# A change to a kernel

A Trainium2 kernel in raw Bass for eight cores. Each change is traced through the code before it is run; then its result is given, and at the end why.

## The inputs

From the reference program:

~~~python
D_MODEL = 1024
BATCH = 8
SEQ = 2048
DEPTH = 2
N_MIXERS = 2
N_CONV_LAYERS = (DEPTH + 1) // 2
N_ATTN_LAYERS = DEPTH // 2
CONV_WIDTH = 31
N_HEADS = 8
HEAD_DIM = D_MODEL // N_HEADS
MOBA_BLOCK = 256
MOBA_TOPK = 3
Q_CHUNK = 64
N_GROUPS = 4
EXPERTS_PER_GROUP = 4
N_EXPERTS = N_GROUPS * EXPERTS_PER_GROUP
EXPERT_HIDDEN = 512
EXPERT_TOPK = 2
PLE_DIM = 256
EPS = 1e-6
NEG_INF = -1e30
kernel_name = 'hybrid_conformer_moba_hmoe'
def setup_inputs(seed: int = 0) -> dict:
    key = jax.random.key(seed)
    ks = jax.random.split(key, 26)
    def nrm(k, shape, scale):
        return jax.random.normal(k, shape, jnp.float32) * scale
    def gain(k, shape):
        return 1.0 + 0.05 * jax.random.normal(k, shape, jnp.float32)
    D = D_MODEL
    return {
        'x': nrm(ks[0], (BATCH, SEQ, D), 1.0),
        'p': nrm(ks[1], (DEPTH, BATCH, SEQ, PLE_DIM), 1.0),
        'g_mix': gain(ks[2], (DEPTH, D)),
        'g_ffn': gain(ks[3], (DEPTH, D)),
        'g_ple': gain(ks[4], (DEPTH, D)),
        'conv_w_pw1': nrm(ks[5], (N_CONV_LAYERS, D, 2 * D), D ** -0.5),
        'conv_b_pw1': nrm(ks[6], (N_CONV_LAYERS, 2 * D), 0.02),
        'conv_w_dw': nrm(ks[7], (N_CONV_LAYERS, CONV_WIDTH, D), CONV_WIDTH ** -0.5),
        'conv_b_dw': nrm(ks[8], (N_CONV_LAYERS, D), 0.02),
        'conv_ln_g': gain(ks[9], (N_CONV_LAYERS, D)),
        'conv_ln_b': nrm(ks[10], (N_CONV_LAYERS, D), 0.02),
        'conv_w_pw2': nrm(ks[11], (N_CONV_LAYERS, D, D), D ** -0.5),
        'conv_b_pw2': nrm(ks[12], (N_CONV_LAYERS, D), 0.02),
        'attn_w_qkv': nrm(ks[13], (N_ATTN_LAYERS, D, 3 * D), D ** -0.5),
        'attn_q_gain': gain(ks[14], (N_ATTN_LAYERS, HEAD_DIM)),
        'attn_k_gain': gain(ks[15], (N_ATTN_LAYERS, HEAD_DIM)),
        'attn_w_o': nrm(ks[16], (N_ATTN_LAYERS, D, D), D ** -0.5),
        'moe_w_group': nrm(ks[17], (DEPTH, D, N_GROUPS), D ** -0.5),
        'moe_b_group': nrm(ks[18], (DEPTH, N_GROUPS), 0.01),
        'moe_w_router': nrm(ks[19], (DEPTH, N_GROUPS, D, EXPERTS_PER_GROUP), D ** -0.5),
        'moe_b_router': nrm(ks[20], (DEPTH, N_GROUPS, EXPERTS_PER_GROUP), 0.01),
        'moe_w_gate': nrm(ks[21], (DEPTH, N_EXPERTS, D, EXPERT_HIDDEN), D ** -0.5),
        'moe_w_up': nrm(ks[22], (DEPTH, N_EXPERTS, D, EXPERT_HIDDEN), D ** -0.5),
        'moe_w_down': nrm(ks[23], (DEPTH, N_EXPERTS, EXPERT_HIDDEN, D), EXPERT_HIDDEN ** -0.5),
        'ple_w_gate': nrm(ks[24], (DEPTH, D, D), D ** -0.5),
        'ple_w_proj': nrm(ks[25], (DEPTH, PLE_DIM, D), PLE_DIM ** -0.5),
    }
~~~

## The kernel

This version passes the check below. Parts that the changes do not touch are left out, as marked.

~~~python
from contextlib import ExitStack
import numpy as np
import concourse.bass as bass
import concourse.mybir as mybir
from concourse.bass_utils import run_bass_kernel_spmd
F32 = mybir.dt.float32
BF16 = mybir.dt.bfloat16
I32 = mybir.dt.int32
ESZ = {F32: 4, BF16: 2, I32: 4}
AF = mybir.ActivationFunctionType
ALU = mybir.AluOpType
AX = mybir.AxisListType
D = 1024
S_LEN = 2048
NC8 = 8
NTT = 4
TT = 512
HALO = 30
CAP = 384
XROWS = CAP + 128
NBR = 3
NSP = 2
NROW = 16 * XROWS + 128 * (NSP + 1)
NA = CAP // 128
IX1 = 16 * CAP
NIDX = IX1 + 16 * 128 + 128
PAGE = 4096
SB0 = 16512
SB1 = 229344
NOV = 10
NIN = 4096
NH = 8
HD = 128
NE = 16
EH = 512
PLE = 256
EPS = 1e-6
NCORES = 8
class Sched:
    def __init__(self, nc, ctx):
        self.nc = nc
        self.ctx = ctx
        self.eng = {'pe': nc.tensor, 'act': nc.scalar, 'dve': nc.vector, 'pool': nc.gpsimd, 'sp': nc.sync}
        self.sem = {}
        self.cnt = {}
        self.nsem = 0
        for e in ['pe', 'act', 'dve', 'pool']:
            self._new_sem(e)
        self.seen = {e: {} for e in self.eng}
        self.W = {}
        self.R = {}
        self.pend = {e: [] for e in self.eng}
        self.dma_sems = []
        self.dma_cnt = []
        self.dma_rr = {'hw': 0, 'sw': 0}
        self.dma_pool = {'hw': list(range(0, 8)), 'sw': list(range(8, 32))}
        for i in range(32):
            self.dma_sems.append(ctx.enter_context(nc.semaphore(f"dq{i}")))
# ... lines 59 to 63 left out
        self.nm = 0
    def alloc(self, name, shape, dt, c, top=False):
        n = ESZ[dt]
        for d in shape[1:]:
# ... lines 68 to 85 left out
    def release(self, a, b):
        hs = sorted(self.holes + [(a, b)])
        out = []
        for (x, y) in hs:
            if out and out[-1][1] == x:
                out[-1] = (out[-1][0], y)
            else:
                out.append((x, y))
        self.holes = out
    def _new_sem(self, e):
        self.nsem += 1
        self.sem[e] = self.ctx.enter_context(self.nc.semaphore(f"s_{e}_{self.nsem}"))
        self.cnt[e] = 0
    def regions(self, ap):
# ... lines 100 to 111 left out
        npart = dims[0][1]
        fd = sorted([(abs(s), n) for (s, n) in dims[1:] if n > 1 and s != 0], reverse=True)
        def expand(ds, base, budget):
            if not ds:
# ... lines 116 to 129 left out
        for (a, b) in expand(fd, f0, 32):
            a, b = a * es, b * es
            if base is None:
                out.append((name, p0, p0 + npart, a, b))
                continue
            a += base
            b += base
# ... lines 137 to 142 left out
    def _ov(a, r):
        return a[0] < r[2] and r[1] < a[1] and a[2] < r[4] and r[3] < a[3]
    def _collect(self, engine, ins, outs):
        toks = []
        rin = [r for a in ins for r in ([a] if isinstance(a, tuple) else self.regions(a))]
        rout = [r for a in outs for r in ([a] if isinstance(a, tuple) else self.regions(a))]
        same = engine == 'pe'
        for r in rin:
# ... lines 151 to 178 left out
    def _record(self, tok, rin, rout):
# ... lines 180 to 186 left out
        for r in rout:
# ... lines 188 to 193 left out
            if rl:
                rl[:] = [x for x in rl if not (x[0] >= r[1] and x[1] <= r[2] and x[2] >= r[3] and x[3] <= r[4])]
    def op(self, engine, fn, ins=(), outs=(), inc=True):
        toks, rin, rout = self._collect(engine, ins, outs)
        self._wait(engine, toks)
        ins_obj = fn(self.eng[engine])
        self.nops += 1
        if inc:
            if self.cnt[engine] >= 30000:
                self._new_sem(engine)
            self.cnt[engine] += 1
            ins_obj.then_inc(self.sem[engine], 1)
            tok = (self.sem[engine], self.cnt[engine], engine)
            for (pi, po) in self.pend[engine]:
                self._record(tok, pi, po)
            self.pend[engine] = []
            self._record(tok, rin, rout)
            return tok
        else:
            self.pend[engine].append((rin, rout))
            return None
    def dma(self, queue, out, in_, ins=(), outs=(), out_idx=None, in_idx=None, elem=0, **kw):
        kind = 'sw' if queue == 'pool' else 'hw'
        ind = out_idx is not None or in_idx is not None
        lst = self.dma_pool[kind]
        i = lst[self.dma_rr[kind] % len(lst)]
        self.dma_rr[kind] += 1
        sem = self.dma_sems[i]
        toks, rin, rout = self._collect('dma', [in_] + [a for a in (out_idx, in_idx) if a is not None] + list(ins),
                                        [out] + list(outs))
        if self.dma_cnt[i] > 0:
            toks.append((sem, self.dma_cnt[i], 'dma'))
        self._wait(queue, toks)
        if ind:
            ins_obj = self.eng[queue].indirect_dma_start(
                out, bass.IndirectOffsetOnAxis(out_idx, 0) if out_idx is not None else None,
                in_, bass.IndirectOffsetOnAxis(in_idx, 0) if in_idx is not None else None,
                element_offset=elem)
        else:
            ins_obj = self.eng[queue].dma_start(out=out, in_=in_, **kw)
        self.dma_cnt[i] += 16
        ins_obj.then_inc(sem, 16)
        tok = (sem, self.dma_cnt[i], 'dma')
        self._record(tok, rin, rout)
        return tok
    def wait_tok(self, engine, tok):
        self._wait(engine, [tok])
    def mm(self, out, lhsT, rhs, start, stop, inc=None, **kw):
        inc = True
        return self.op('pe', lambda e: e.matmul(out, lhsT=lhsT, rhs=rhs, start=start, stop=stop, **kw),
                       ins=[lhsT, rhs], outs=[out], inc=inc)
    def transpose(self, out, in_, ident):
        return self.op('pe', lambda e: e.transpose(out, in_, ident), ins=[in_, ident], outs=[out])
    def act(self, out, in_, func, bias=None, scale=None, eng='act'):
        ins = [in_]
        kw = {}
        if bias is not None:
            kw['bias'] = bias
            if not isinstance(bias, (int, float)):
                ins.append(bias)
        if scale is not None:
            kw['scale'] = scale
            if not isinstance(scale, (int, float)):
                ins.append(scale)
        return self.op('act', lambda e: e.activation(out=out, in_=in_, func=func, **kw), ins=ins, outs=[out])
    def tt(self, eng, out, in0, in1, op):
        return self.op(eng, lambda e: e.tensor_tensor(out=out, in0=in0, in1=in1, op=op), ins=[in0, in1], outs=[out])
    def ts(self, eng, out, in0, s1, op0, s2=None, op1=None):
        ins = [in0]
        if not isinstance(s1, (int, float)):
            ins.append(s1)
        if s2 is not None and not isinstance(s2, (int, float)):
            ins.append(s2)
        if op1 is None:
            return self.op(eng, lambda e: e.tensor_scalar(out=out, in0=in0, scalar1=s1, scalar2=None, op0=op0),
                           ins=ins, outs=[out])
        return self.op(eng, lambda e: e.tensor_scalar(out=out, in0=in0, scalar1=s1, scalar2=s2, op0=op0, op1=op1),
                       ins=ins, outs=[out])
    def stt(self, out, in0, scalar, in1, op0, op1):
        ins = [in0, in1]
        if not isinstance(scalar, (int, float)):
            ins.append(scalar)
        return self.op('dve', lambda e: e.scalar_tensor_tensor(out=out, in0=in0, scalar=scalar, in1=in1, op0=op0, op1=op1),
                       ins=ins, outs=[out])
    def copy(self, eng, out, in_):
        if eng == 'act':
            return self.op('act', lambda e: e.copy(out=out, in_=in_), ins=[in_], outs=[out])
        return self.op(eng, lambda e: e.tensor_copy(out=out, in_=in_), ins=[in_], outs=[out])
    def recip(self, out, in_):
        return self.op('dve', lambda e: e.reciprocal(out=out, in_=in_), ins=[in_], outs=[out])
    def reduce(self, out, in_, op):
        return self.op('dve', lambda e: e.tensor_reduce(out=out, in_=in_, axis=AX.X, op=op), ins=[in_], outs=[out])
    def memset(self, eng, ap, val):
        return self.op(eng, lambda e: e.memset(ap, val), ins=[], outs=[ap])
class Packer:
    def __init__(self):
        self.cols = []
        self.off = {}
        self.n = 0
    def add(self, name, arr):
        arr = np.ascontiguousarray(arr, dtype=np.float32)
        assert arr.shape[0] == 128, (name, arr.shape)
        arr = arr.reshape(128, -1)
        self.off[name] = self.n
        self.n += arr.shape[1]
        self.cols.append(arr)
    def build(self):
        return np.ascontiguousarray(np.concatenate(self.cols, axis=1))
def feat_cols(v):
    v = np.asarray(v, dtype=np.float32)
    return v.reshape(-1, 128).T
def prm_layout():
    off = {}
    n = 0
    for name, w in [('g_mix', 16), ('g_ffn', 16), ('g_ple', 16), ('b_pw1', 16), ('b_dwP', 32),
                    ('ln_gP', 32), ('ln_bP', 32), ('b_pw2', 8), ('q_gain', 1), ('k_gain', 1),
                    ('wr0', 160), ('wr1', 160), ('rb0', 20), ('rb1', 20)]:
        off[name] = n
        n += w
    return off, n
def pack_params(inp):
# ... lines 315 to 319 left out
    for nm, key in (('b_dwP', 'conv_b_dw'), ('ln_gP', 'conv_ln_g'), ('ln_bP', 'conv_ln_b')):
        pk.add(nm, np.tile(np.asarray(inp[key][0], dtype=np.float32).reshape(32, 32).T, (4, 1)))
# ... lines 322 to 329 left out
    for l in range(2):
        b = np.concatenate([np.asarray(inp['moe_b_group'][l], dtype=np.float32).reshape(4),
                            np.asarray(inp['moe_b_router'][l], dtype=np.float32).reshape(16)])
        pk.add(f'rb{l}', np.tile(b[None, :], (128, 1)))
# ... lines 334 to 337 left out
def pack_conv(inp):
    wdw = np.asarray(inp['conv_w_dw'][0], dtype=np.float32).reshape(31, 32, 32)
    wsh = np.zeros((4, 32, 32, 9, 4), dtype=np.float32)
    for i in range(4):
        for v in range(9):
            for j in range(4):
                k = 4 * v + i - j - 2
                if 0 <= k <= 30:
                    wsh[i, :, :, v, j] = wdw[k].T
    p = np.arange(128)
    blk = (p[:, None] // 32 == p[None, :] // 32).astype(np.float32)
    m32 = (p[:, None] % 32 == p[None, :] % 32).astype(np.float32)
    return np.ascontiguousarray(np.concatenate([wsh.reshape(128, 32 * 36), blk, m32], axis=1))
def cst_layout():
    off = {}
    n = 0
    for name, w in [('ident', 128), ('tri', 128), ('ab', 8 * 17), ('negm', 64), ('id9', 9), ('colv', 16),
                    ('ecol', 16), ('eid', 16), ('desc', 4), ('ovi', NOV), ('pid', 1)]:
        off[name] = n
        n += w
    return off, n
def make_consts():
    pk = Packer()
    pk.add('ident', np.eye(128, dtype=np.float32))
    p = np.arange(128)[:, None]
    f = np.arange(128)[None, :]
    pk.add('tri', (f >= p).astype(np.float32))
    slopes = np.array([2.0 ** (-(i + 1)) for i in range(8)], dtype=np.float64)
    ab = np.zeros((128, 8, 17), dtype=np.float64)
    for h in range(8):
        for d in range(17):
            ab[:, h, d] = slopes[h] * (np.arange(128) - 128.0 * (d - 1))
    pk.add('ab', ab.reshape(128, 136))
    negm = np.zeros((128, 8, 8), dtype=np.float32)
    for i8 in range(8):
        j = (8 + i8) // 2
        for n in range(8):
            if n >= j:
                negm[:, i8, n] = -1e30
    pk.add('negm', negm.reshape(128, 64))
    id9 = np.zeros((128, 9))
    id9[np.arange(8), np.arange(8)] = 1.0
    pk.add('id9', id9)
    colv = np.zeros((128, 8, 2))
    for h in range(8):
        colv[32 + h, h, :] = 1.0
        colv[64, h, 1] = 128.0 * slopes[h]
    pk.add('colv', colv.reshape(128, 16))
    one = np.ones((128, 1))
    pk.add('ecol', one * (np.arange(16)[None, :] * CAP - 1.0))
    pk.add('eid', one * np.arange(16)[None, :])
    pk.add('desc', one * np.array([[4.0, 3.0, 2.0, 1.0]]))
    pk.add('ovi', one * np.arange(NOV)[None, :])
    pk.add('pid', np.arange(128)[:, None])
    arr = pk.build()
    off, n = cst_layout()
    assert off == pk.off and n == arr.shape[1]
    return arr
def make_rh0():
    slopes = np.array([2.0 ** (-(i + 1)) for i in range(8)])
    rh0 = np.zeros((72, S_LEN), dtype=np.float32)
    rh0[32:40] = -slopes[:, None] * (np.arange(S_LEN) % 256)[None, :]
    rh0[64] = 1.0
    return rh0
def build_program(phases=('A', 'B0', 'C0', 'D', 'B1', 'C1'), debug=False):
    nc = bass.Bass("TRN2", target_bir_lowering=False)
    PO, NPRM = prm_layout()
    CO, NCST = cst_layout()
    def din(name, shape):
        return nc.dram_tensor(name, list(shape), F32, kind="ExternalInput").ap()
    xP = din("xP", [128, NTT, NC8, TT])
    pT = din("pT", [2, PLE, S_LEN])
    prm_d = din("prm", [128, NPRM])
    cst_d = din("cst", [128, NCST])
    cva_d = din("cva", [128, 32 * 36 + 256])
    rh0_d = din("rh0", [72, S_LEN])
    w_pw1 = din("w_pw1", [NC8, 128, 2 * D])
    w_pw2 = din("w_pw2", [128, NC8, D])
    w_qkv = din("w_qkv", [NH, 128, 3 * D])
    w_o = din("w_o", [128, NC8, D])
    w_moe = din("w_moe", [2, NE, 128, 3 * NIN])
    w16 = [nc.dram_tensor(f"w16_{l}", [NE, 128, 3 * NIN], BF16, kind="Internal").ap() for l in range(2)]
    xnd = nc.dram_tensor("xnd", [S_LEN, D], BF16, kind="Internal").ap()
    idxd = nc.dram_tensor("idxd", [NIDX, 1], I32, kind="Internal").ap()
    gpd = nc.dram_tensor("gpd", [NC8, 128, 4, TT], BF16, kind="Internal").ap()
    ysd = nc.dram_tensor("ysd", [NROW, D], F32, kind="Internal").ap()
    w_pg = din("w_pg", [2, 128, NC8, D])
    w_pp = din("w_pp", [2, PLE, D])
    yT = nc.dram_tensor("yT", [D, S_LEN], F32, kind="ExternalOutput").ap()
    dbg = nc.dram_tensor("dbg", [128, 8192], F32, kind="ExternalOutput").ap() if debug else None
    with ExitStack() as ctx:
        S = Sched(nc, ctx)
        def sb(name, shape, dt, c=ctx):
            return S.alloc(name, shape, dt, c)
        h = sb("h", [128, NC8, S_LEN], F32)
        xg = [None]
        slots = sb("slots", [128, 16, 2], I32)
        nov_all = sb("nov_all", [128, 2, 3], I32)
        def w_rows_of(l):
            return (w16[l] if l else w_moe[l]).rearrange("e p (a n) -> (e p a) n", n=2048)
        wcomb = sb("wcomb", [128, 2, 16], F32)
        prm = sb("prm_s", [128, NPRM], F32)
        cst = sb("cst_s", [128, NCST], F32)
        ones_bf = sb("ones_bf", [128, 128], BF16)
        tri_bf = sb("tri_bf", [128, 128], BF16)
# ... lines 443 to 446 left out
        PS = [ctx.enter_context(nc.psum_tensor(f"ps{i}", [128, 512], F32)) for i in range(8)]
        ps_rr = [0]
        ps_set = [list(range(8))]
        def next_ps():
            lst = ps_set[0]
            b = lst[ps_rr[0] % len(lst)]
            ps_rr[0] += 1
            return PS[b]
        ident = cst[:, CO['ident']:CO['ident'] + 128]
        def xn(c, lo, n):
            return xg[0][:, c, lo:lo + n]
        def P(name, j=0, n=1):
            return prm[:, PO[name] + j:PO[name] + j + n]
        S.dma('sp', cst[:], cst_d)
        S.dma('sp', prm[:], prm_d)
        x_toks = []
# ... lines 463 to 469 left out
        def pump(n):
            for _ in range(n):
                l, e, j = casts.pop(0)
                if len(cast_toks) >= 2:
                    S.wait_tok('pool', cast_toks[-2])
                cast_toks.append(S.dma('pool', w16[l][e, :, j * NIN:(j + 1) * NIN].rearrange("p (a n) -> p a n", n=2048),
                      w_moe[l, e, :, j * NIN:(j + 1) * NIN].rearrange("p (a n) -> p a n", n=2048),
                      outs=[("w16", 0, 1, (l * NE + e) * 3 + j, (l * NE + e) * 3 + j + 1)]))
        S.osem = ctx.enter_context(nc.semaphore("osem"))
        S.ocur = sb("ocur", [128, 8], I32)
        S.ocf = sb("ocf", [128, 8], F32)
        S.octr = sb("octr", [128, 1], F32)[:]
        S.owc = sb("owc", [128, 4], F32)
# ... lines 483 to 486 left out
        S.memset('dve', ones_bf[:], 1.0)
        S.copy('dve', tri_bf[:], cst[:, CO['tri']:CO['tri'] + 128])
        S.copy('dve', idb[:], ident)
        for i in range(16):
            S.ts('dve', tokid[:, i:i + 1], cst[:, CO['pid']:CO['pid'] + 1], float(i * 128), ALU.add)
        def tts(tt):
            return slice(tt * TT, (tt + 1) * TT)
        dbg_toks = []
        def dump(ap, col):
            if dbg is None:
                return
            np_, n = ap.shape[0], ap.shape[1]
            dbg_toks.append(S.dma('sp', dbg[0:np_, col:col + n], ap))
        def rms_tile(tt, gname, gl, out_fn):
            ps = next_ps()
            for c in range(NC8):
                S.act(sq[:, c % 2, :], h[:, c, tts(tt)], AF.Square)
                S.mm(ps[:], ones_bf[:], sq[:, c % 2, :], start=(c == 0), stop=(c == NC8 - 1))
            S.act(rt[:], ps[:], AF.Ln, bias=EPS, scale=1.0 / D)
            S.act(rstd[:], rt[:], AF.Exp, scale=-0.5)
            for c in range(NC8):
                S.stt(out_fn(c), h[:, c, tts(tt)], P(gname, gl * 8 + c), rstd[:], ALU.mult, ALU.mult)
        def barrier():
            toks = []
            for e in ['pe', 'act', 'dve', 'pool']:
                if S.cnt[e] > 0:
                    toks.append((S.sem[e], S.cnt[e], e))
            for i, sem in enumerate(S.dma_sems):
                if S.dma_cnt[i] > 0:
                    toks.append((sem, S.dma_cnt[i], 'dma'))
            for e in ['pe', 'act', 'dve', 'pool', 'sp']:
                S._wait(e, toks)
        def phase_A(pc):
            NG = 32
            GW = 8 + TT
            pb_ = ExitStack()
            if True:
                xg[0] = sb('xgA', [128, NC8, S_LEN], BF16, pc)
                gc = sb("gc", [128, NG, GW], BF16, pb_)
# ... lines 526 to 532 left out
                def load_w1(c):
                    S.dma('pool', w1[:, c % 4].rearrange("p q k n -> p (q k n)"), w_pw1[c])
# ... lines 535 to 547 left out
                def zero(n):
                    for _ in range(min(n, len(zj))):
                        j = zj.pop(0)
                        S.dma('sp', ysd[j * 128:(j + 1) * 128, :].rearrange("p (a n) -> p a n", n=512),
                              zt[:].unsqueeze(1).to_broadcast([128, 2, 512]), outs=[("ysdz", 0, 1, j, j + 1)])
                S.dma('sp', idxd.rearrange("(p a) o -> p (a o)", p=128), zi[:], outs=[("idx", 0, 1, 0, 100)])
                def build(c):
                    S.tt('dve', dg[:, c % 2], m32.unsqueeze(1).to_broadcast([128, 36, 4, 32]),
                         cva[:, c * 144:(c + 1) * 144].rearrange("p (a j) -> p a j", j=4).unsqueeze(3).to_broadcast([128, 36, 4, 32]),
                         ALU.mult)
# ... lines 558 to 560 left out
                def pw1(c, tt):
                    pa = next_ps()
                    pg = next_ps()
                    for k in range(NC8):
                        S.mm(pa[:], w1[:, c % 4, 0, k, :], xn(k, tt * TT, TT), k == 0, k == NC8 - 1)
                    for k in range(NC8):
                        S.mm(pg[:], w1[:, c % 4, 1, k, :], xn(k, tt * TT, TT), k == 0, k == NC8 - 1)
                    S.act(sg[:, tt % 2, :], pg[:], AF.Sigmoid, bias=P('b_pw1', 8 + c))
                    S.stt(gp[:, c % 3, :, tt * 128:(tt + 1) * 128].rearrange("p i u -> p u i"),
                          pa[:].rearrange("p (u i) -> p u i", i=4), P('b_pw1', c),
                          sg[:, tt % 2, :].rearrange("p (u i) -> p u i", i=4), ALU.add, ALU.mult)
                def regroup(c):
                    S.dma('sp', gpd[c], gp[:, c % 3], outs=[("gpd", 0, 1, c, c + 1)])
                    for i in range(4):
                        S.dma('sp', gc[32 * i:32 * i + 32, 4 * c:4 * c + 4, 8:GW],
                              gpd[c].rearrange("(g c) i u -> i c g u", c=32)[i], ins=[("gpd", 0, 1, c, c + 1)])
                    if c + 4 < NC8:
                        load_w1(c + 4)
                def stats(g):
                    S.mm(P1[:], blk[:], gc[:, g, 8:GW], g == 0, g == NG - 1)
                    S.mm(P2[:], blk[:], sq[:, g % 2, :], g == 0, g == NG - 1)
                def conv(c):
                    for gg in range(4):
                        g = 4 * c + gg
                        ps = next_ps()
                        for v in range(9):
                            S.mm(ps[:], dg[:, c % 2, gg * 9 + v].rearrange("p j c -> p (j c)"), gc[:, g, v:v + TT],
                                 v == 0, v == 8)
                        S.act(gc[:, g, 8:GW], ps[:], AF.Identity, bias=P('b_dwP', g))
                        S.act(sq[:, g % 2, :], gc[:, g, 8:GW], AF.Square)
                        if g:
                            stats(g - 1)
# ... lines 593 to 637 left out
                def pw2(tt):
                    for co in range(NC8):
                        ps = next_ps()
                        for k in range(NC8):
                            y = yx[:, k, :].rearrange("p (i u) -> p i u", i=4)[:, :, tt * 128:(tt + 1) * 128]
                            S.mm(ps[:].rearrange("p (i u) -> p i u", i=4), w2[:, k, co * 128:(co + 1) * 128], y,
                                 k == 0, k == NC8 - 1)
                        hv = h[:, co, tts(tt)].rearrange("p (u i) -> p i u", i=4)
                        S.stt(hv, ps[:].rearrange("p (i u) -> p i u", i=4), P('b_pw2', co), hv, ALU.add, ALU.add)
                return pw2
        def phase_B(l, tile_fn, prev):
            EC = CO['ecol']
            with ExitStack() as pc:
# ... lines 651 to 662 left out
                def load_w(e):
                    for j in range(3):
                        if l:
                            S.dma('sp', ring[e % NBR][:, j * NIN:(j + 1) * NIN], w16[l][e, :, j * NIN:(j + 1) * NIN],
                                  ins=[("w16", 0, 1, (l * NE + e) * 3 + j, (l * NE + e) * 3 + j + 1)])
                        else:
                            S.dma('pool', ring[e % NBR][:, j * NIN:(j + 1) * NIN].rearrange("p (a n) -> p a n", n=2048),
                                  w_moe[l, e, :, j * NIN:(j + 1) * NIN].rearrange("p (a n) -> p a n", n=2048))
                def load_ov(e):
                    for j in range(6):
                        S.dma('pool', ring[e % NBR][:, j * 2048:(j + 1) * 2048], w_rows_of(l),
                              in_idx=ov0[:, 2 + j, e - NE:e - NE + 1],
                              ins=[("w16", 0, 1, l * NE * 3, (l + 1) * NE * 3)])
# ... lines 676 to 687 left out
                def T(name, shape):
                    return sb(f"{name}_{l}", shape, F32, rc)
                NB = 12
                lb2 = T("r_lb", [128, 16, 20])
                R = {}
# ... lines 693 to 732 left out
                def bc(ap, n):
                    return ap.unsqueeze(2).to_broadcast([128, ap.shape[1], n])
                def first_of(t, tq, mq, nt):
                    S.tt('dve', tq[:], t, desc.unsqueeze(1).to_broadcast([128, nt, 4]), ALU.mult)
                    S.reduce(mq[:], tq[:], ALU.max)
                    S.tt('dve', t, tq[:], bc(mq[:], 4), ALU.is_equal)
                def xnorm(tt):
                    for c in range(NC8):
                        S.stt(xnb[:, tt % 2, c, :], h[:, c, tts(tt)], P('g_ffn', l * 8 + c), rstd[:], ALU.mult, ALU.mult)
                def rows(tt):
                    for i4 in range(4):
                        i = tt * 4 + i4
                        pb = next_ps()[:].bitcast(BF16)
                        for c in range(NC8):
                            S.transpose(pb[:, c * 128:(c + 1) * 128], xnb[:, tt % 2, c, i4 * 128:(i4 + 1) * 128], idb[:])
                        S.copy('act', xrow[:, i % 3, :], pb)
                        S.dma('sp', xnd[i * 128:(i + 1) * 128, :], xrow[:, i % 3, :], outs=[("xnd", 0, 1, i, i + 1)])
# ... lines 750 to 765 left out
                def back(t0, nt):
                    T1 = slice(t0, t0 + nt)
                    V = {k_: v_[:, 0:nt] for k_, v_ in R.items()}
# ... lines 769 to 844 left out
                def wts(t0, nt):
                    T1 = slice(t0, t0 + nt)
                    fl = "p t g e -> p t (g e)"
                    V = {k_: v_[:, 0:nt] for k_, v_ in R.items()}
# ... lines 849 to 863 left out
                def load_xs():
                    for q in range(NSP):
                        S.dma('pool', xs[:, q:q + 1], idxd, in_idx=ov0[:, 0, q:q + 1], ins=[("idx", 0, 1, 0, 51)])
# ... lines 867 to 960 left out
                NEX = NE + NSP
                tiles_of = [CAP // 128] * NE + [1] * NSP
                def load_x(e):
                    for a in range(tiles_of[e]):
                        S.dma('pool', xt[:, e % 2, a, :], xnd,
                              in_idx=xi[:, e * NA + a:e * NA + a + 1] if e < NE else xs[:, e - NE:e - NE + 1],
                              ins=[("xnd", 0, 1, 0, 16)])
                def trans(e, b):
                    for a in range(tiles_of[e]):
                        pb = next_ps()[:].bitcast(BF16)
                        for c in range(NC8):
                            S.transpose(pb[:, c * 128:(c + 1) * 128], xt[:, b, a, c * 128:(c + 1) * 128], idb2[:])
                        S.copy('act' if a == 1 else 'dve', xT_[:, b, :, a * 128:(a + 1) * 128],
                               pb.rearrange("p (c t) -> p c t", t=128))
                def wsl(e, j, k, lo, n):
                    w = EH if j < 2 else D
                    base = j * NIN + k * w + lo
                    return ring[e % NBR][:, base:base + n]
                def gate_up(e, b):
                    n = tiles_of[e] * 128
                    for hc in range(4):
                        pg = next_ps()
                        pu = next_ps()
                        for k in range(NC8):
                            S.mm(pg[:, 0:n], wsl(e, 0, k, hc * 128, 128), xT_[:, b, k, 0:n], k == 0, k == NC8 - 1)
                        for k in range(NC8):
                            S.mm(pu[:, 0:n], wsl(e, 1, k, hc * 128, 128), xT_[:, b, k, 0:n], k == 0, k == NC8 - 1)
                        S.act(sgs[:, hc % 2, 0:n], pg[:, 0:n], AF.Silu)
                        S.tt('dve', hdn[:, b, hc, 0:n], pu[:, 0:n], sgs[:, hc % 2, 0:n], ALU.mult)
# ... lines 990 to 1032 left out
        def overflow(l, nov_i, tok_nov, ovf, ring, xt, xT_, hdn, ysb, idb2, wfull, xs, c_loads, some):
            T_, A_, V, G, Y = nc.tensor, nc.scalar, nc.vector, nc.gpsimd, nc.sync
            engs_ = (T_, A_, V, G, Y)
            engs = [e.engine for e in engs_]
            why = "a count of 16 experts"
            def val(j, hi):
                return nc.values_load(nov_i[0:1, j:j + 1], engines=engs, min_val=0, max_val=hi,
                                      skip_runtime_bounds_check_because=why)
# ... lines 1041 to 1049 left out
            def to(e):
                if cur[0] is not None and cur[0] is not e:
                    sync()
                cur[0] = e
                return e
            def sync():
                if cur[0] is not None and cur[0] is not G and cur[0] is not Y:
                    cur[0].drain()
                nc.all_engine_barrier()
                cur[0] = None
            def gdma(fns):
                to(G)
                for f in fns:
                    f().then_inc(osem, 16)
                G.drain()
            def w_fns():
                return [lambda j=j: G.indirect_dma_start(ring[0][:, j * 2048:(j + 1) * 2048], None, w_rows,
                                                         bass.IndirectOffsetOnAxis(ci[:, 2 + j:3 + j], 0))
                        for j in range(6)]
            def w0(j, k, lo, n):
                base = j * NIN + k * (EH if j < 2 else D) + lo
                return ring[0][:, base:base + n]
# ... lines 1072 to 1200 left out
        def phase_C(l, held, early_out=None, nxt=None):
            wpg, wpp, ptb, cc = held
            with ExitStack() as pc:
# ... lines 1204 to 1209 left out
                RC, RD = PS[7], PS[6]
                ps_set[0] = list(range(6))
                def gather(i):
                    if i < 16:
                        for k in range(2):
                            S.dma('pool', gb[:, i % 3, k, :], ysd, in_idx=slots[:, i, k:k + 1],
                                  ins=[("ysd", 0, 1, 0, 64), ("ysdz", 0, 1, 0, 100)])
                sq4 = sb(f"sq4_{l}", [128, 4, TT], BF16, pc)
                def prep(i):
                    if i < 16:
                        g = gb[:, i % 3]
                        S.act(g[:, 0, :], g[:, 0, :], AF.Copy, scale=wcomb[:, 0, i:i + 1])
                        S.stt(g[:, 0, :], g[:, 1, :], wcomb[:, 1, i:i + 1], g[:, 0, :], ALU.mult, ALU.add)
                def combine(i):
                    if i >= 16:
                        return
                    g = gb[:, i % 3]
                    for q in range(2):
                        ps = next_ps()
                        for c4 in range(4):
                            c = q * 4 + c4
                            S.transpose(ps[:, c4 * 128:(c4 + 1) * 128], g[:, 0, c * 128:(c + 1) * 128], ident)
                        hv = h[:, q * 4:q * 4 + 4, i * 128:(i + 1) * 128]
                        S.tt('dve', hv, ps[:].rearrange("p (a b) -> p a b", b=128), hv, ALU.add)
                    gather(i + 3)
                def sqs(tt, half):
                    for c in range(half * 4, half * 4 + 4):
                        S.act(sq4[:, c % 4, :], h[:, c, tts(tt)], AF.Square)
                def ssum(ps, half):
                    for c in range(half * 4, half * 4 + 4):
                        S.mm(ps[:], ones_bf[:], sq4[:, c % 4, :], start=(c == 0), stop=(c == NC8 - 1))
                    if half:
                        S.act(rt[:], ps[:], AF.Ln, bias=EPS, scale=1.0 / D)
                        S.act(rstd[:], rt[:], AF.Exp, scale=-0.5)
                def norm(tt, dst, gname, gl, half):
                    for c in range(half * 4, half * 4 + 4):
                        S.stt(dst[:, c, tts(tt)], h[:, c, tts(tt)], P(gname, gl * 8 + c), rstd[:], ALU.mult, ALU.mult)
# ... lines 1247 to 1262 left out
                for tt in range(NTT):
# ... lines 1264 to 1269 left out
                    for co in range(NC8):
# ... lines 1271 to 1280 left out
                        for k in range(NC8):
                            S.mm(pg[:], wpg[:, k, co * 128:(co + 1) * 128], xgC[:, k, tts(tt)], k == 0, k == NC8 - 1)
                        for k in range(2):
                            S.mm(pp[:], wpp[:, k, co * 128:(co + 1) * 128], ptb[:, k, tts(tt)], k == 0, k == 1)
                        S.act(sgc[:, r % 2, :], pg[:], AF.Sigmoid)
                        S.tt('dve', tc_[:, r % 3, :], pp[:], sgc[:, r % 2, :], ALU.mult)
# ... lines 1287 to 1306 left out
        class Attn:
            def __init__(self):
                self.xc = ExitStack()
                self.pc = ExitStack()
                self.xg = sb('xgD', [128, NC8, S_LEN], BF16, self.xc)
            def load_head(self, hh):
                b = hh % 2
                for j in range(3):
                    S.dma('pool', self.wh[:, b, j].rearrange("p k n -> p (k n)"), w_qkv[hh, :, j * D:(j + 1) * D])
            def pre(self):
                self.wh = S.alloc("wh", [128, 2, 3, NC8, HD], BF16, self.pc, True)
                self.load_head(0)
                self.load_head(1)
        def phase_D(pd, dd_):
            SCALE = HD ** -0.5
            VW = HD + 1
            pc, xc = dd_.pc, dd_.xc
            wh, load_head = dd_.wh, dd_.load_head
            if True:
                xg[0] = dd_.xg
                ao = sb("ao", [128, NH, S_LEN], BF16, pd)
                qT_ = sb("qT", [128, 2, S_LEN], BF16, pc)
                kT_ = sb("kT", [128, 2, S_LEN], BF16, pc)
                vh = sb("vh", [128, 2, 16, VW], BF16, pc)
                q32 = sb("q32", [128, 2, TT], F32, pc)
# ... lines 1332 to 1334 left out
                msk = sb("msk", [128, 8, 8], F32, pc)
                rh = sb("rh", [128, 2, S_LEN], BF16, pc)
                esl = sb("esl", [128, 2, 2, 9, 128], BF16, pc)
                qgs = sb("qgs", [128, 1], F32, pc)
# ... lines 1339 to 1342 left out
                NPT = 4
# ... lines 1344 to 1350 left out
                MISC = PS[7]
                a_rr, s_rr, p_rr, o_rr = [0], [0], [0], [0]
                def bank(rr, lst):
                    rr[0] += 1
                    return PS[lst[(rr[0] - 1) % len(lst)]]
                def proj(hh, first=False):
                    b = hh % 2
                    for par in range(2):
                        S.op('dve', lambda e, par=par: e.tensor_scalar(
                            out=esl[0:72, b, par], in0=cst[0:72, CO['id9']:CO['id9'] + 9].unsqueeze(2).to_broadcast([72, 9, 128]),
                            scalar1=cst[0:72, CO['colv'] + hh * 2 + par:CO['colv'] + hh * 2 + par + 1], scalar2=None,
                            op0=ALU.add),
                            ins=[cst[0:72, CO['id9']:CO['id9'] + 9], cst[0:72, CO['colv']:CO['colv'] + 16]],
                            outs=[esl[0:72, b, par]])
                    tiles = [(1, tt) for tt in range(NTT)] + [(0, tt) for tt in range(NTT)]
                    pst = {}
                    def A(n):
                        j, tt = tiles[n]
                        if first and n == 2:
                            rms_tile(3, 'g_mix', 1, lambda c: xn(c, 3 * TT, TT))
                        ps = bank(a_rr, [5, 6])
                        for k in range(NC8):
                            S.mm(ps[:], wh[:, b, j, k, :], xn(k, tt * TT, TT), k == 0, k == NC8 - 1)
                        S.act(sq[:, n % 2, :], ps[:], AF.Square)
                        pst[n] = ps
                    def B(n):
                        S.mm(MISC[:], ones_bf[:], sq[:, n % 2, :], True, True)
                        S.act(rtD[n % 2][:], MISC[:], AF.Ln, bias=EPS, scale=1.0 / HD)
                        S.act(rsD[n % 2][:], rtD[n % 2][:], AF.Exp, scale=-0.5)
                    def C(n):
                        j, tt = tiles[n]
                        d32 = q32[:, n % 2, :]
                        if j == 1:
                            S.stt(d32, pst[n][:], P('k_gain'), rsD[n % 2][:], ALU.mult, ALU.mult)
                            S.copy('dve', kT_[:, b, tts(tt)], d32)
                            S.reduce(ksum[:, b, 2 * tt:2 * tt + 2], d32.rearrange("p (a b) -> p a b", b=256), ALU.add)
                        elif tt < 2:
                            S.stt(qT_[:, b, tts(tt)], pst[n][:], qgs[:], rsD[n % 2][:], ALU.mult, ALU.mult)
                        else:
                            S.stt(d32, pst[n][:], P('q_gain'), rsD[n % 2][:], ALU.mult, ALU.mult)
                            S.ts('dve', qT_[:, b, tts(tt)], d32, SCALE, ALU.mult)
                    for n in range(10):
                        if n >= 2:
                            C(n - 2)
                        if first and 1 <= n <= 8:
                            B(n - 1)
                        if n < 8:
                            A(n)
                        if not first and 1 <= n <= 8:
                            B(n - 1)
                        yield
                    for tt in (2, 3):
                        for i4 in range(4):
                            i8 = tt * 4 + i4 - 8
                            S.mm(MISC[:, i8 * 8:(i8 + 1) * 8], q32[:, tt % 2, i4 * 128:(i4 + 1) * 128], ksum[:, b], True, True)
                    S.tt('dve', gs[:], MISC[:, 0:64].rearrange("p (a b) -> p a b", b=8),
                         cst[:, CO['negm']:CO['negm'] + 64].rearrange("p (a b) -> p a b", b=8), ALU.add)
                    for i8 in range(8):
                        S.op('dve', lambda e, i8=i8: e.max(out=top8[:, i8, :], in_=gs[:, i8, :]),
                             ins=[gs[:, i8, :]], outs=[top8[:, i8, :]])
                    S.tt('dve', msk[:], gs[:], top8[:, :, 2:3].to_broadcast([128, 8, 8]), ALU.is_lt)
                    S.ts('dve', msk[:], msk[:], -30000.0, ALU.mult)
                    yield
                    for g4 in range(4):
                        ps = bank(a_rr, [5, 6])
                        for i4 in range(4):
                            i = g4 * 4 + i4
                            for k in range(NC8):
                                S.mm(ps[:, i4 * 128:(i4 + 1) * 128], xn(k, i * 128, 128), wh[:, b, 2, k, :],
                                     k == 0, k == NC8 - 1)
                            if i4 == 1:
                                yield
                        S.copy('act', vh[:, b, g4 * 4:(g4 + 1) * 4, 0:HD], ps[:].rearrange("p (a b) -> p a b", b=HD))
                        if g4 < 2:
                            for i4 in range(4):
                                S.transpose(MISC[0:8, i4 * 128:(i4 + 1) * 128], msk[:, g4 * 4 + i4, :], ident)
                            S.copy('dve', rh[0:8, b, 1024 + g4 * 512:1024 + (g4 + 1) * 512], MISC[0:8, :])
                        yield
                    if hh + 2 < NH:
                        load_head(hh + 2)
                def attention(hh, side, nside):
                    b = hh % 2
                    steps, taken = [0], [0]
                    late = []
                    def tick():
                        steps[0] += 1
                        while side is not None and taken[0] * 34 < steps[0] * nside:
                            taken[0] += 1
                            next(side, None)
                    def emit_s(jq, n):
                        own = n == jq
                        c0 = 128 if own else 0
                        ssel = 8 if (own or jq <= 3) else n
                        ps = bank(s_rr, [2, 3, 4])
                        q0 = jq * 256
                        for par in range(2):
                            lo = q0 + (c0 if par else 0)
                            w = q0 + 256 - lo
                            o = ps[:, par * 256:par * 256 + w]
                            kt = 2 * n + par
                            S.mm(o, kT_[:, b, kt * 128:(kt + 1) * 128], qT_[:, b, lo:lo + w], True, False)
                            S.mm(o, esl[0:72, b, par, ssel, :], rh[0:72, b, lo:lo + w], False, True)
                        pb = pt_[:, p_rr[0] % NPT]
                        p_rr[0] += 1
                        tot = 384 if own else 512
                        dlt = 2 * jq - 2 * n + 1
                        S.act(pb.rearrange("p a b -> p (a b)")[:, 0:tot], ps[:, 0:tot], AF.Exp,
                              bias=cst[:, CO['ab'] + hh * 17 + dlt:CO['ab'] + hh * 17 + dlt + 1])
                        if own:
                            S.tt('dve', pb[:, :, 0:128], pb[:, :, 0:128],
                                 tri_bf[:].unsqueeze(1).to_broadcast([128, 2, 128]), ALU.mult)
                        return pb
                    def emit_pv(jq, n, pb, pod):
                        own = n == jq
                        for par in range(2):
                            for qi in range(2):
                                if own and par and not qi:
                                    continue
                                col = 0 if (own and par) else qi * 128
                                S.mm(pod[:, qi * VW:(qi + 1) * VW], pb[:, par, col:col + 128], vh[:, b, 2 * n + par, :],
                                     n == 0 and par == 0 and qi == 0, own and (par == 1 or qi == 0), skip_group_check=True)
                    def finish(jq, pod):
                        r = rec[:, jq % 2, :]
                        pv = pod[:, 0:2 * VW].rearrange("p (a b) -> p a b", b=VW)
                        S.recip(r.unsqueeze(2), pv[:, :, HD:VW])
                        S.tt('dve', aot[:, jq % 2], pv[:, :, 0:HD], r.unsqueeze(2).to_broadcast([128, 2, HD]), ALU.mult)
                        def tail():
                            ps = bank(s_rr, [2, 3, 4])[:].bitcast(BF16)
                            for qi in range(2):
                                S.transpose(ps[:, qi * 128:(qi + 1) * 128], aot[:, jq % 2, qi, :], idb[:])
                            S.copy('dve', ao[:, hh, jq * 256:(jq + 1) * 256], ps[:, 0:256])
                        late.append(tail)
                    work = [(jq, n) for jq in range(8) for n in range(jq + 1)]
                    LA = 2
                    pbs = {}
# ... lines 1486 to 1489 left out
                        if i + LA < len(work):
                            pbs[i + LA] = emit_s(*work[i + LA])
                        tick()
                        if n == 0:
                            pods[jq] = bank(o_rr, [0, 1])
                        emit_pv(jq, n, pbs.pop(i), pods[jq])
                        if n != jq and late:
                            late.pop(0)()
                        if n == jq:
                            finish(jq, pods[jq])
                            if jq >= 2:
                                pump(1)
                    while late:
                        late.pop(0)()
                    while side is not None and next(side, 0) is None:
                        pass
                ps_set[0] = [0, 1, 2, 3, 4]
                for _ in proj(0, True):
                    pass
                ps_set[0] = list(range(8))
                for hh in range(NH):
                    side = proj(hh + 1) if hh + 1 < NH else None
                    if side is None:
                        xc.close()
                        wo = sb("wo", [128, NC8, D], BF16, pd)
                        for c in range(0, NC8, 2):
                            S.dma('pool', wo[:, c:c + 2, :], w_o[:, c:c + 2, :])
                    attention(hh, side, 19)
                while casts:
                    pump(1)
                pc.close()
                def pwo(tt):
                    for co in range(NC8):
                        ps = next_ps()
                        for k in range(NC8):
                            S.mm(ps[:], wo[:, k, co * 128:(co + 1) * 128], ao[:, k, tts(tt)], k == 0, k == NC8 - 1)
                        S.tt('dve', h[:, co, tts(tt)], ps[:], h[:, co, tts(tt)], ALU.add)
                return pwo
        yv = yT.rearrange("(c p) t -> p c t", p=128)
        out_toks = []
        stored = [False]
        prev, tile_fn = None, None
        for ph in phases:
            if ph == 'A':
                prev = ExitStack()
                tile_fn = phase_A(prev)
            elif ph == 'B0':
                held = phase_B(0, tile_fn, prev)
            elif ph == 'B1':
                held = phase_B(1, tile_fn, prev)
            elif ph == 'C0':
                attn = Attn()
                phase_C(0, held, nxt=attn)
            elif ph == 'C1':
                if ph == phases[-1] and dbg is None:
                    phase_C(1, held, early_out=lambda co, tt: out_toks.append(
                        S.dma('sp', yv[:, co, tt * TT:(tt + 1) * TT], h[:, co, tt * TT:(tt + 1) * TT])))
                    stored[0] = True
                else:
                    phase_C(1, held)
# ... lines 1550 to 1560 left out
_CACHE = {}
LAST = {}
def pk_rows(w):
    w = np.asarray(w, dtype=np.float32)
    return np.ascontiguousarray(w.reshape(-1, 128, w.shape[1]).transpose(1, 0, 2))
def pack_moe(inputs):
    g = np.asarray(inputs['moe_w_gate'], dtype=np.float32).reshape(2, NE, 8, 128, EH).transpose(0, 1, 3, 2, 4)
    u = np.asarray(inputs['moe_w_up'], dtype=np.float32).reshape(2, NE, 8, 128, EH).transpose(0, 1, 3, 2, 4)
    d = np.asarray(inputs['moe_w_down'], dtype=np.float32).reshape(2, NE, 4, 128, D).transpose(0, 1, 3, 2, 4)
    return np.ascontiguousarray(np.concatenate([a.reshape(2, NE, 128, NIN) for a in (g, u, d)], axis=3))
def run(inputs, phases=('A', 'B0', 'C0', 'D', 'B1', 'C1'), debug=False):
    key = (tuple(phases), debug)
    if key not in _CACHE:
# ... lines 1574 to 1577 left out
    prm = pack_params(inputs)
    cst = make_consts()
    shared = {
        "prm": prm, "cst": cst, "cva": pack_conv(inputs), "rh0": make_rh0(),
        "w_pw1": pk_rows(inputs['conv_w_pw1'][0]).reshape(128, NC8, 2, NC8, 128).transpose(3, 0, 2, 1, 4).reshape(NC8, 128, 2 * D).copy(),
        "w_pw2": pk_rows(inputs['conv_w_pw2'][0]),
# ... lines 1584 to 1600 left out
def kernel(**inputs):
    return run(inputs)
~~~

## The check

Each version is built for the chip and then run in the instruction-level simulator with its race detector on. The run must end, and the outputs must be finite and agree with the reference within bounds. A version can fail by a data race, a semaphore race, a deadlock, NaN or inf, wrong values, a read of memory that it has not written, or a refusal by the build. The simulator fills memory that was never written with NaN and refuses most reads of bytes that still belong to an earlier tile. The race detector takes semaphore waits and drains, with what follows from them, as order. Queue order serves between TensorE's matmuls and transposes, except in the row-tile case below; on another engine it does not order a compute instruction's write after an earlier compute instruction's read, whatever the distance. It also counts as data races, when nothing orders them, two engines on one PSUM bank and 32-partition quadrant, reads included; two matmuls from different row tiles of one tiling mode into one bank and quadrant; and two Pool instructions in which different Q7 cores both read or both write the same 16 partitions, the cores being counted from each operand's start partition. A wait on an engine's compute instruction covers its earlier compute instructions. Most reads of SBUF or PSUM bytes last written under another tensor's name are refused, padding included.

## Change 1, to the kernel above

~~~diff
--- before.py
+++ after.py
@@ -24,6 +24,7 @@
 NA = CAP // 128
 IX1 = 16 * CAP
 NIDX = IX1 + 16 * 128 + 128
+NSTEEP = 2
 PAGE = 4096
 SB0 = 16512
 SB1 = 229344
@@ -396,7 +397,7 @@
 def make_rh0():
     slopes = np.array([2.0 ** (-(i + 1)) for i in range(8)])
     rh0 = np.zeros((72, S_LEN), dtype=np.float32)
-    rh0[32:40] = -slopes[:, None] * (np.arange(S_LEN) % 256)[None, :]
+    rh0[32:32 + NSTEEP] = -slopes[:NSTEEP, None] * (np.arange(S_LEN) % 256)[None, :]
     rh0[64] = 1.0
     return rh0
 def build_program(phases=('A', 'B0', 'C0', 'D', 'B1', 'C1'), debug=False):
@@ -1392,6 +1393,8 @@
                     for n in range(10):
                         if n >= 2:
                             C(n - 2)
+                        if 2 <= n < 8:
+                            yield
                         if first and 1 <= n <= 8:
                             B(n - 1)
                         if n < 8:
@@ -1443,19 +1446,25 @@
                         ssel = 8 if (own or jq <= 3) else n
                         ps = bank(s_rr, [2, 3, 4])
                         q0 = jq * 256
+                        flat = hh >= NSTEEP
+                        plain = flat and ssel == 8
                         for par in range(2):
                             lo = q0 + (c0 if par else 0)
                             w = q0 + 256 - lo
                             o = ps[:, par * 256:par * 256 + w]
                             kt = 2 * n + par
-                            S.mm(o, kT_[:, b, kt * 128:(kt + 1) * 128], qT_[:, b, lo:lo + w], True, False)
+                            S.mm(o, kT_[:, b, kt * 128:(kt + 1) * 128], qT_[:, b, lo:lo + w], True, plain)
+                            if plain:
+                                continue
                             S.mm(o, esl[0:72, b, par, ssel, :], rh[0:72, b, lo:lo + w], False, True)
                         pb = pt_[:, p_rr[0] % NPT]
                         p_rr[0] += 1
                         tot = 384 if own else 512
                         dlt = 2 * jq - 2 * n + 1
-                        S.act(pb.rearrange("p a b -> p (a b)")[:, 0:tot], ps[:, 0:tot], AF.Exp,
-                              bias=cst[:, CO['ab'] + hh * 17 + dlt:CO['ab'] + hh * 17 + dlt + 1])
+                        pf_ = pb.rearrange("p a b -> p (a b)")
+                        for lo, hi in ((0, 256), (256, tot)) if plain else ((0, tot),):
+                            ai = CO['ab'] + hh * 17 + dlt + flat - (lo > 0)
+                            S.act(pf_[:, lo:hi], ps[:, lo:hi], AF.Exp, bias=cst[:, ai:ai + 1])
                         if own:
                             S.tt('dve', pb[:, :, 0:128], pb[:, :, 0:128],
                                  tri_bf[:].unsqueeze(1).to_broadcast([128, 2, 128]), ALU.mult)
@@ -1514,7 +1523,7 @@
                         wo = sb("wo", [128, NC8, D], BF16, pd)
                         for c in range(0, NC8, 2):
                             S.dma('pool', wo[:, c:c + 2, :], w_o[:, c:c + 2, :])
-                    attention(hh, side, 19)
+                    attention(hh, side, 25)
                 while casts:
                     pump(1)
                 pc.close()
~~~

### Trace

1. The hunks in order.
 - New constant `NSTEEP = 2`.
 - `make_rh0`: rows 32:34 carry -slope·(q % 256). Rows 34:40 stay zero, and row 64 stays 1.
 - `proj`: a bare `yield` after `C(n - 2)` for n = 2..7.
 - `emit_s`: heads 2..7 (`flat`) with `ssel == 8` (`plain`) skip the `esl`/`rh` matmul, and the first matmul gets stop=True. This touches PSUM banks 2, 3, 4.
 - `emit_s` Exp: two ACT calls when plain, and the `ab` column index moves by `flat - (lo > 0)`. This touches `pt_` and `cst`.
 - `attention(hh, side, 25)` replaces 19.

2. `make_rh0` shapes: `slopes[:2, None]` is (2,1) and the position row is (1,2048), so the product is (2,2048) into `rh0[32:34]`. The array is still `(72, S_LEN)` and starts as zeros, so `rh0_d` is unchanged in shape. No row of `rh` loses its writer, because the zeros are real input data. The load of `rh` itself is in left-out lines, but the change does not touch it.

3. What the second matmul added before: `esl[p, par, s] = id9[p,s] + colv[p,h,par]`. Rows 0..7 select block n's mask, row 32+h multiplies `rh` row 32+h (-slope·u, with u = q % 256), and row 64 adds 128·slope for par 1. `id9` has ones only in columns 0..7, so s = 8 selects no mask. Heads 0 and 1 still read their own rows 32 and 33, with `flat` False and the old index, so both are unchanged.

4. Flat head, not plain (jq > 3, n < jq): row 32+h now multiplies zero. The remaining terms are the mask and 128·slope for par 1. The bias column is dlt+1, which is slope·(p - 128·(2jq-2n+1)). The total for par 0 is slope·(p - 256(jq-n) - 128), and par 1 is 128·slope higher. This equals the true ALiBi term plus slope·(u - 128).

5. Flat head, plain: no mask and no row 64. For columns 0:256 the index is dlt+1, giving slope·(p - 256(jq-n) - 128). For columns 256:tot the index is dlt, giving slope·(p - 256(jq-n)). Both again equal the true term plus slope·(u - 128). Could one query receive different shifts across its keys? At jq = 5, blocks n = 0..4 follow step 4 and the own block follows step 5. The extra term depends only on u in each, so `finish` divides it out through the ones column of `vh`, as a softmax constant.

6. Does dropping the mask lose a selection? For jq <= 3 there are at most three past blocks against MOBA_TOPK = 3, and the old code also used ssel 8 there. The own block is always kept and its triangle comes from `tri_bf`. The mask is dropped only where it was already not selected.

7. Index bounds: `ab` has 17 columns per head. The largest is jq = 7, n = 0: dlt = 15, plus 1 is 16, the last column, with slope·(p - 1920), as step 4 needs. The smallest is the own block, second half: dlt = 1, 1+1-1 = 1. Nothing crosses into a neighbouring head. `flat` and `(lo > 0)` are Python bools, so the index stays an integer.

8. Range: can the missing -slope·u overflow Exp? The steepest flat head is 2, with slope 0.125. The own block's second half has bias up to 0.125·127 = 15.9. Normalized q and k of length near 11.3 with SCALE bound the score near 11.3 times the gains. Even e^30 is finite in fp32 and bf16. Entries above the diagonal are therefore finite before `tri_bf` multiplies them by 0. At the low end, query u = 0 sees its own key at bias -16, so its sum stays far above the smallest normal fp32 number and `recip` gets no zero. Neither inf nor NaN arises here.

9. PSUM groups: in the plain case par 0 is one matmul with start and stop, then par 1 is another into columns 256 upward of the same bank. The Trainium skill's PSUM page says `first_mm` clears bits over the bank but leaves data. Nothing accumulates onto par 0 later, so its values survive. Non-plain tiles close each par's pair before the next opens.

10. Coverage of the reads: for own, par 0 writes 0:256. Par 1 has lo = q0+128, w = 128 and writes 256:384; tot = 384, so the second Exp reads exactly 256:384. Otherwise both halves are 256 wide and tot = 512. The two Exps write `pf_` 0:256 and 256:tot, the same bytes of the bf16 `pt_` slot that the single Exp filled. No unwritten column is read.

11. Ordering of the new ACT call: `S.act` passes `in_`, the bias column and `out` to `op`, which collects, waits, increments and records. The first Exp and the second touch disjoint outputs. The DVE triangle multiply declares both par halves, so each Exp's write is among its dependencies. The PV matmuls declare their slices of `pb`. Bank reuse by a later `emit_s`, or by `tail` on the same `[2, 3, 4]`, declares the bank region as an output, against two recorded reads. The interiors of `_collect` and `_record` are partly left out. The printed calls give them complete regions, and the printed lines of `_record` drop only reads whose region is wholly covered by the write.

12. Could the variable `lo` be clobbered? The loop rebinds it after the par loop, and nothing later in `emit_s` uses it. The conditional tuple after `in` parses as one expression.

13. Yield count: ten in the n loop, one after the mask, two for each of four g4 trips: 19. The new condition holds for n = 2..7, adding 6: 25, matching `nside`. In `tick`, step 34 gives taken = 25. Later steps call `next(side, None)` on an ended generator, which is harmless. The final `while` drains any rest, since a yield gives None and exhaustion gives 0.

14. State across the new yield at n = 2: `C(0)` has been emitted, and `B` and `A(2)` have not. The attention code emitted there uses banks 0..4, `pt_`, `aot` and `rec`. `proj` holds banks 5 and 6, MISC (bank 7), `sq`, `q32` and `rtD`/`rsD`. At n = 7, `pst[6]` is still live in its bank, and only `proj` rotates `[5, 6]`. `proj(0, True)` is consumed with no attention beside it. The mask matmuls read `q32` after `C(7)`, with no new yield between. Every wait targets an instruction already emitted, so no cycle forms.

15. Legality: each bias is a [128,1] fp32 SBUF column and each input is one PSUM bank read by ScalarE. The flat heads add 6·14 = 84 ACT increments, and `op` handles its 30000 threshold. No allocation grows.

16. Weighing: no fault was found. The riskiest new piece is the shifted `ab` column beside tiles that still use the `esl` matmul. It is closed by `ai = CO['ab'] + hh * 17 + dlt + flat - (lo > 0)`, which gives every key of a query the same shift. The second risk, the split Exp, is closed by `S.act` declaring each half. The forecast is that the version passes.

Verdict before the run: it passes the check (chance of passing: 95 in 100).

### Result

The version failed with a data race.

~~~text
PsumBankConflict: PSUM bank conflict (core 0): Activation READ(ps3) and the earlier PE WRITE(ps3) both use PSUM bank 3, partitions 0-31, and nothing orders them: the earlier instruction is PE instruction #5110 and engine Activation is only synchronized with PE instructions through #5109.
Prior Instruction I-14297 :  PE Matmult out=[dt.float32@ps3_set+256:[[512, 128], [1, 128]]] in=[dt.bfloat16@qT_12085_set+128:[[4096, 128], [1, 128]], dt.bfloat16@kT_12086_set+128:[[4096, 128], [1, 128]]] start_tensor_calc=True stop_tensor_calc=True tile_size=(128, 128) tile_position=(0, 0)  update:S[s_pe_1]++1
Current Instruction I-14300 : ACT Activation out=[dt.bfloat16@pt_12098_set:[[2048, 128], [1, 256]]] in=[dt.float32@ps3_set:[[512, 128], [1, 256]], dt.float32@cst_s_48_set+292:[[528, 128], [1, 1]], 1, 0] func=ActivationFunctionType.Exp  update:S[s_act_2]++1
~~~

## Trying a fix

The Activation reads `ps3` columns 0:256 with bias at `cst` column 292, which is `CO['ab']` 256 + 2·17 + 1 + 1: head 2, own block, first Exp half. The PE write at `ps3_set+256`, 128 columns wide, with `qT` and `kT` at 128, is the par 1 matmul of jq = n = 0, instruction #5110. ACT has waited only through #5109, par 0, because the split Exp declares `ps[:, 0:256]` alone. The columns are disjoint, but bank and quadrant are shared. The former `ps[:, 0:tot]` overlapped both writes. Reuse has the mirror fault: the next par 0 matmul or `tail` transpose overlaps only the first half's recorded read, so PE may write while the second Exp reads. Declaring `ps[:, 0:tot]` as input of each half orders both ends; an extra PE wait would cure only the first.

~~~diff
--- before.py
+++ after.py
@@ -1465,5 +1465,7 @@
                         for lo, hi in ((0, 256), (256, tot)) if plain else ((0, tot),):
                             ai = CO['ab'] + hh * 17 + dlt + flat - (lo > 0)
-                            S.act(pf_[:, lo:hi], ps[:, lo:hi], AF.Exp, bias=cst[:, ai:ai + 1])
+                            S.op('act', lambda e: e.activation(out=pf_[:, lo:hi], in_=ps[:, lo:hi], func=AF.Exp,
+                                                               bias=cst[:, ai:ai + 1]),
+                                 ins=[ps[:, 0:tot], cst[:, ai:ai + 1]], outs=[pf_[:, lo:hi]])
                         if own:
                             S.tt('dve', pb[:, :, 0:128], pb[:, :, 0:128],
~~~

Each Exp now waits for both par matmuls, and each later PE write into columns 0:256 meets a recorded read `0:tot` carrying the second Exp's count. `op` calls the lambda at once, so the loop variables are current. The executed operands, the number of increments and the space stay as they were. The par 1 write already precedes both calls, so no cycle arises. What remains is a hidden value or ordering fault elsewhere; the shift arithmetic and the 25 yields recount correctly. Chance of passing: 93 in 100.

The patched version passed the check.

The run confirms that declaring `ps[:, 0:tot]` clears the reported race; it was not run on a chip. The patch cures the fault and gives up the first Exp's overlap with par 1's matmul. Its reuse half was not tested alone, and "or `tail` transpose" is false: `emit_pv` has by then waited for both Exps of that bank's last tile. The exposed write is an `emit_s` matmul soon after a `tail` has shifted the banks. That the widened reads order this write also rests on lines of `_collect` and `_record` that are left out.

## Why change 1 failed

The deciding rule is the check's: two engines on one PSUM bank and quadrant must be ordered, even at disjoint columns. Before the change one Exp read the whole `0:tot`, so column overlap happened to give every wait that the bank needed. The Trainium skill's PSUM page says a TensorE write overlapping a ScalarE read in one bank × quadrant raises `PSUM_COLLISION`, mostly with wrong read data, at disjoint columns too. A chip would be exposed whenever the two overlap in time.

The trace in hindsight. Step 11 went wrong. It held that "The printed calls give them complete regions" and looked at the two Exps' outputs and at later bank reuse, but did not ask what the first Exp waits for while par 1's matmul writes the same bank. It assumed that a byte region is a sufficient dependency in PSUM. Printed code shows otherwise: `_ov` tests column overlap, and `act` declares the input slice and the bias, nothing more of the bank. For reuse it counted "two recorded reads", though a par 0 write to 0:256 meets only the first of them.

Step 9 cited the PSUM page for `first_mm` alone and left out its collision rule. Step 10 proved the columns disjoint, which is exactly why no wait arises, and took that only as coverage. Step 15 counted "one PSUM bank read by ScalarE" as legality without asking who else was in that bank. Step 16 repeated the error: it called the split Exp "closed by `S.act` declaring each half", and the patched version had to widen that declaration.

Step 13 also has a small slip, without effect on the result: after 25 yields the generator has not ended. The 26th `next`, at step 35, resumes it after its last yield, issues `load_head(hh + 2)` where there is such a head, and only then ends it.

Recounted, the ALiBi arithmetic of steps 3 to 7, the 84 added ACT increments and the 25 yields stand.

To carry over. When one read of a PSUM tile is split into column ranges in a scheduler that tracks bytes, check that each part is still ordered after every earlier access by another engine to that bank and quadrant, not only after the writer of its own columns, and that the next access there by another engine is ordered after every part.
